# A change to a kernel

A Trainium2 kernel in Tile. Each change is traced through the code before it is run; then its result is given, and at the end why.

## The inputs

From the reference program:

~~~python
D_MODEL = 2048
BATCH = 1
SEQ = 256
DEPTH = 1
N_HEADS = 16
HEAD_DIM = 128
ATT_WIDTH = N_HEADS * HEAD_DIM
MOBA_BLOCK = 256
MOBA_TOPK = 3
QUERY_CHUNK = 32
LRU_WIDTH = D_MODEL
LRU_BLOCKS = 16
LRU_BLOCK_W = LRU_WIDTH // LRU_BLOCKS
CONV_WIDTH = 4
LRU_C = 8.0
D_FF = int(math.ceil(8 * D_MODEL / 3 / 256)) * 256
IN_COLS = 3 * ATT_WIDTH + 2 * LRU_WIDTH + 2 * D_MODEL
SPLIT_POINTS = (ATT_WIDTH, 2 * ATT_WIDTH, 3 * ATT_WIDTH,
                3 * ATT_WIDTH + LRU_WIDTH, 3 * ATT_WIDTH + 2 * LRU_WIDTH,
                3 * ATT_WIDTH + 2 * LRU_WIDTH + D_MODEL)
EPS = 1e-6
NEG_INF = -1e30
kernel_name = "moba_rglru_gated_hybrid"
_drawn_inputs = setup_inputs
def setup_inputs(seed: int = 0) -> dict:
    key = jax.random.key(seed)
    ks = jax.random.split(key, 20)
    L = DEPTH
    nrm = lambda k, shape, fan_in: jax.random.normal(k, shape, jnp.float32) * fan_in ** -0.5
    u = jax.random.uniform(ks[11], (L, LRU_WIDTH), jnp.float32, minval=0.9, maxval=0.999)
    a0 = u ** (1.0 / LRU_C)
    lam = jnp.log(a0) - jnp.log1p(-a0)
    return {
        "x": jax.random.normal(ks[0], (BATCH, SEQ, D_MODEL), jnp.float32),
        "norm1_w": 1.0 + 0.05 * jax.random.normal(ks[1], (L, D_MODEL), jnp.float32),
        "w_in": nrm(ks[2], (L, D_MODEL, IN_COLS), D_MODEL),
        "q_norm_w": 1.0 + 0.05 * jax.random.normal(ks[3], (L, HEAD_DIM), jnp.float32),
        "k_norm_w": 1.0 + 0.05 * jax.random.normal(ks[4], (L, HEAD_DIM), jnp.float32),
        "conv_w": nrm(ks[5], (L, CONV_WIDTH, LRU_WIDTH), CONV_WIDTH),
        "conv_b": 0.01 * jax.random.normal(ks[6], (L, LRU_WIDTH), jnp.float32),
        "w_rg_a": nrm(ks[7], (L, LRU_BLOCKS, LRU_BLOCK_W, LRU_BLOCK_W), LRU_BLOCK_W),
        "b_rg_a": 0.01 * jax.random.normal(ks[8], (L, LRU_WIDTH), jnp.float32),
        "w_rg_x": nrm(ks[9], (L, LRU_BLOCKS, LRU_BLOCK_W, LRU_BLOCK_W), LRU_BLOCK_W),
        "b_rg_x": 0.01 * jax.random.normal(ks[10], (L, LRU_WIDTH), jnp.float32),
        "lru_lambda": lam,
        "w_proj_attn": nrm(ks[12], (L, ATT_WIDTH, D_MODEL), ATT_WIDTH),
        "w_proj_lru": nrm(ks[13], (L, LRU_WIDTH, D_MODEL), LRU_WIDTH),
        "w_out": nrm(ks[14], (L, D_MODEL, D_MODEL), D_MODEL),
        "norm2_w": 1.0 + 0.05 * jax.random.normal(ks[15], (L, D_MODEL), jnp.float32),
        "w_ffn_gate": nrm(ks[16], (L, D_MODEL, D_FF), D_MODEL),
        "w_ffn_up": nrm(ks[17], (L, D_MODEL, D_FF), D_MODEL),
        "w_ffn_down": nrm(ks[18], (L, D_FF, D_MODEL), D_FF),
    }
def setup_inputs(seed=0):
    import zlib
    import numpy as np
    out = dict(_drawn_inputs(seed))
    spreads = {}
    factors = {'q_norm_w': 7.271, 'k_norm_w': 7.168, 'conv_b': 3.803, 'b_rg_a': 64.0, 'b_rg_x': 64.0}
    for name, (base, spread) in spreads.items():
        noise = np.random.default_rng([zlib.crc32(name.encode()), seed]).standard_normal(out[name].shape)
        drawn = base * np.exp(spread * noise) if base else spread * noise
        out[name] = __import__('jax').numpy.asarray(drawn.astype(out[name].dtype))
    for name, factor in factors.items():
        out[name] = (out[name] * factor).astype(out[name].dtype)
    return out
~~~

## The kernel

This version passes the check below.

~~~python
import math
from contextlib import ExitStack
import numpy as np
import concourse.bass as bass
import concourse.tile as tile
from concourse import mybir
from concourse._compat import with_exitstack
F32 = mybir.dt.float32
F32R = mybir.dt.float32r
AF = mybir.ActivationFunctionType
OP = mybir.AluOpType
AX = mybir.AxisListType
P = 128
D = 2048
T = 256
H = 16
HD = 128
DFF = 5632
EPS = 1e-6
CB = 512
KT = 4
NB = D // CB
NF = DFF // CB
SCALE = HD ** -0.5
MASKED = 1e30
V_N1, V_N2, V_CW, V_CB, V_BA, V_BX, V_LAM = 0, 16, 32, 96, 112, 128, 144
V_QN, V_KN = 160, 161
NV = 162
@with_exitstack
def layer(ctx: ExitStack, tc: tile.TileContext, x, xT, vecs, w_in, w_rg_a, w_rg_x,
          w_pa, w_pl, w_out, w_g, w_u, w_d, out):
    nc = tc.nc
    pe, act, dve, pool, sync = nc.tensor, nc.scalar, nc.vector, nc.gpsimd, nc.sync
    const = ctx.enter_context(tc.tile_pool(name="const", bufs=1))
    wp = ctx.enter_context(tc.tile_pool(name="wp", bufs=1))
    arena = ctx.enter_context(tc.tile_pool(name="arena", bufs=1))
    tmp = ctx.enter_context(tc.tile_pool(name="tmp", bufs=1))
    small = ctx.enter_context(tc.tile_pool(name="small", bufs=2))
    dram = ctx.enter_context(tc.tile_pool(name="dram", bufs=1, space=bass.MemoryType.DRAM))
    psum = ctx.enter_context(tc.tile_pool(name="psum", bufs=2, space=bass.MemoryType.PSUM))
    ctx.enter_context(tc.manual_schedule())
    x_rows = x.rearrange("(h p) n -> p h n", p=P)
    xT_rows = xT.rearrange("(k p) t -> p k t", p=P)
    out_rows = out.rearrange("(h p) n -> p h n", p=P)
    pieces = []
    def block_pieces(w, col, nk):
        for k in range(0, nk, KT):
            pieces.append((w, k, col))
    plan = []
    def block(kind, j, w, col, nk):
        plan.append((kind, j, len(pieces), nk // KT))
        block_pieces(w, col, nk)
    for b in range(NB):
        for n, kind in enumerate("qkv"):
            block(kind, b, w_in, n * D + b * CB, D // P)
    for j in range(NB):
        block("ga", j, w_in, 5 * D + j * CB, D // P)
    for j in range(NB):
        block("pa", j, w_pa, j * CB, D // P)
    for b in range(NB):
        block("xr", b, w_in, 3 * D + b * CB, D // P)
        block("yr", b, w_in, 4 * D + b * CB, D // P)
        block("gl", b, w_in, 6 * D + b * CB, D // P)
    for j in range(NB):
        block("pl", j, w_pl, j * CB, D // P)
    for j in range(NB):
        block("wo", j, w_out, j * CB, D // P)
    for j in range(NF):
        block("fg", j, w_g, j * CB, D // P)
        block("fu", j, w_u, j * CB, D // P)
    for j in range(NB):
        block("fd", j, w_d, j * CB, DFF // P)
    raw, parts = {}, {}
    def load(n):
        if n >= len(pieces):
            return
        w, k, c = pieces[n]
        raw[n] = wp.tile([P, KT, CB], F32, name="w_raw", bufs=4)
        src = w[k * P:(k + KT) * P, c:c + CB].rearrange("(k p) n -> p k n", p=P)
        if n == 0:
            return src
        if n > 1:
            sync.dma_start(raw[n], src)
        else:
            for s in range(0, KT, 2):
                sync.dma_start(raw[n][:, s:s + 2], src[:, s:s + 2])
    def halves_of(r, hi, lo):
        act.activation(hi, r, AF.Copy)
        dve.tensor_tensor(lo, r, hi.bitcast(F32), op=OP.subtract)
    def split(n, step=2):
        if n >= len(pieces):
            return
        parts[n] = []
        for s in range(2):
            r = raw[n][:, 2 * s:2 * s + 2, :]
            hi = wp.tile([P, 2, CB], F32R, name="w_hi", bufs=4)
            lo = wp.tile([P, 2, CB], F32R, name="w_lo", bufs=4)
            parts[n].append((hi, lo))
            if step == 2:
                halves_of(r, hi, lo)
        if step == 2:
            del raw[n]
    first = const.tile([P, 1], F32, name="first")
    dve.memset(first, 1.0)
    act.activation(first, first, AF.Copy, scale=first)
    vec = const.tile([P, NV], F32, name="vec")
    sync.dma_start(vec, vecs)
    def v(base, k=0):
        return vec[:, base + k:base + k + 1]
    def act_block(tag, name):
        return arena.tile([P, 2, KT, T], F32R, name=name, tag=tag)
    hT = [act_block(f"h{c}", "hT") for c in range(NB)]
    xc = [tmp.tile([P, KT, T], F32, name="xc", tag=f"t{c}") for c in range(NB)]
    def load_x(c):
        sync.dma_start(xc[c], xT_rows[:, c * KT:(c + 1) * KT, :])
    def scaled_part(dst, src, base, c, k):
        s = v(base, c * KT + k)
        act.activation(dst[:, 0, k, :], src[:, k, :], AF.Copy, scale=s)
        dve.scalar_tensor_tensor(dst[:, 1, k, :], src[:, k, :], s, dst[:, 0, k, :].bitcast(F32),
                                 op0=OP.mult, op1=OP.subtract)
    def scaled_parts(dst, src, base, c):
        for k in range(KT):
            scaled_part(dst, src, base, c, k)
    src0 = load(0)
    for k in range(KT):
        sync.dma_start(xc[0][:, k], xT_rows[:, k, :])
        sync.dma_start(raw[0][:, k], src0[:, k])
    load_x(1)
    load(1)
    load_x(2)
    load(2)
    load_x(3)
    split(0, 1)
    for k in range(KT):
        scaled_part(hT[0], xc[0], V_N1, 0, k)
        hi, lo = parts[0][k // 2]
        halves_of(raw[0][:, k], hi[:, k % 2], lo[:, k % 2])
    del raw[0]
    ones = const.tile([P, P], F32, name="ones")
    ident = const.tile([P, P], F32, name="ident")
    dist = const.tile([P, 3 * P], F32, name="dist")
    mhalf = const.tile([P, 16], F32, name="mhalf")
    pool.memset(ones, 1.0)
    pool.memset(mhalf, -0.5)
    pool.affine_select(ident, ones, pattern=[[-1, P]], base=0, channel_multiplier=1,
                       compare_op=OP.is_equal, fill=0.0)
    pool.iota(dist[:, :P], pattern=[[-1, P]], base=0, channel_multiplier=1,
              allow_small_or_imprecise_dtypes=True)
    pool.iota(dist[:, P:], pattern=[[-1, 2 * P]], base=P, channel_multiplier=1,
              allow_small_or_imprecise_dtypes=True)
    pool.affine_select(dist[:, :P], dist[:, :P], pattern=[[-1, P]], base=0, channel_multiplier=1,
                       compare_op=OP.is_ge, fill=MASKED)
    pool.affine_select(dist[:, P:], dist[:, P:], pattern=[[-1, 2 * P]], base=P, channel_multiplier=1,
                       compare_op=OP.is_ge, fill=MASKED)
    def rsqrt_mean(name, ss, n, width, where=small):
        r = where.tile([P, width], F32, name=name)
        pool.tensor_scalar(r, ss, 1.0 / n, EPS, op0=OP.mult, op1=OP.add)
        pool.tensor_tensor(r, r, mhalf[:, :width], op=OP.pow)
        return r
    st = {}
    def rows_of(r):
        box = const.tile([P, T], F32, name="rb")
        def on_pe():
            t = aux()
            for h in range(2):
                pe.transpose(t[:, h * P:(h + 1) * P], r[:, h:h + 1].to_broadcast([P, P]), ident)
            later(1, lambda: act.activation(box, t[:, :T], AF.Copy))
        later(1, on_pe, True)
        return box
    def square(c, src, tags, name):
        if c == 0:
            st["sq"] = feat_tile(tags[0], "sq", tags[2])
            act.activation(st["sq"], src, AF.Square)
        else:
            q = feat_tile(tags[1], "sqj", tags[2])
            act.activation(q, src, AF.Square)
            dve.tensor_tensor(st["sq"], st["sq"], q, op=OP.add)
        if c == NB - 1:
            norm(name)
    def norm(name):
        sq = st["sq"]
        dve.tensor_tensor(sq[:, 0:2], sq[:, 0:2], sq[:, 2:4], op=OP.add)
        dve.tensor_tensor(sq[:, 0], sq[:, 0], sq[:, 1], op=OP.add)
        def sums():
            t = aux()
            for h in range(2):
                pe.matmul(t[:, h:h + 1], sq[:, 0, h * P:(h + 1) * P], ones[:, 0:1], start=True, stop=True,
                          skip_group_check=True)
            def after():
                ss = const.tile([P, 2], F32, name="ss" + name)
                act.activation(ss, t[:, 0:2], AF.Copy)
                st["rstd" + name] = rsqrt_mean("rstd" + name, ss, D, 2, const)
                st["rb" + name] = rows_of(st["rstd" + name])
            later(1, after)
        later(1, sums, True)
    cpos = const.tile([P, 16], F32, name="cpos")
    cneg = const.tile([P, 16], F32, name="cneg")
    def softplus_consts():
        lam = vec[:, V_LAM:V_LAM + 16]
        a, e, z, z2, q = (const.tile([P, 16], F32, name=f"sp{i}") for i in range(5))
        dve.tensor_scalar(a, lam, -1.0, None, op0=OP.mult)
        dve.tensor_tensor(e, a, lam, op=OP.max)
        act.activation(e, e, AF.Exp, scale=-1.0)
        dve.tensor_scalar(z, e, 2.0, None, op0=OP.add)
        dve.reciprocal(z, z)
        dve.tensor_tensor(z, z, e, op=OP.mult)
        dve.tensor_tensor(z2, z, z, op=OP.mult)
        dve.tensor_scalar(q, z2, 1.0 / 19, None, op0=OP.mult)
        for n in (17, 15, 13, 11, 9, 7, 5, 3):
            dve.scalar_tensor_tensor(q, q, 1.0 / n, z2, op0=OP.add, op1=OP.mult)
        dve.scalar_tensor_tensor(q, q, 1.0, z, op0=OP.add, op1=OP.mult)
        dve.tensor_scalar(a, a, 0.0, None, op0=OP.max)
        dve.scalar_tensor_tensor(a, q, 2.0, a, op0=OP.mult, op1=OP.add)
        dve.tensor_scalar(cpos, a, 8.0, None, op0=OP.mult)
        dve.tensor_scalar(cneg, a, -8.0, None, op0=OP.mult)
    tasks = []
    now = [0]
    order = [0]
    def later(delay, fn, on_pe=False):
        order[0] += 1
        tasks.append((now[0] + delay, order[0], on_pe, fn))
    def run_due():
        due = sorted(t for t in tasks if t[0] <= now[0] and not t[2])
        for t in due:
            tasks.remove(t)
            t[3]()
        due = sorted(t for t in tasks if t[0] <= now[0] and t[2])
        if due:
            tasks.remove(due[0])
            due[0][3]()
    def aux():
        return psum.tile([P, 2 * CB], F32, name="aux", tag="aux", bufs=1)
    def transposed(src):
        t = aux()
        tv = t.rearrange("p (k h t) -> p k h t", k=KT, h=2)
        for k in range(KT):
            for h in range(2):
                pe.transpose(tv[:, k, h, :], src[:, h, k * P:(k + 1) * P], ident)
        return t
    def parts_of(dst, src):
        act.activation(dst[:, 0], src, AF.Copy)
        later(1, lambda: dve.tensor_tensor(dst[:, 1], src, dst[:, 0].bitcast(F32), op=OP.subtract))
    def gather(acc, dst, then):
        def half(g):
            d = dst[:, 2 * g:2 * g + 2]
            act.activation(d, acc[g][:, :, 1, :], AF.Copy)
            dve.tensor_tensor(d, acc[g][:, :, 0, :], d, op=OP.add)
        later(0, lambda: half(0))
        later(1, lambda: (half(1), then()))
    def half_tile(tag, name, pool_=None, **kw):
        return (pool_ or tmp).tile([P, 2, CB], F32, name=name, tag=tag, **kw)
    def rows(r):
        return r[:, None, :].to_broadcast([P, KT, T])
    def feat(t):
        return t.rearrange("p (k t) -> p k t", k=KT)
    def feat_tile(tag, name, pool_=None):
        return (pool_ or tmp).tile([P, KT, T], F32, name=name, tag=tag)
    attT, lruT, merged, h2T, mid = [], [], [], [], []
    heads = {}
    def qk_done(kind, b, acc):
        def evac():
            s = half_tile("t0" if kind == "q" else "t1", kind + "s")
            for h in range(2):
                act.activation(s[:, h], acc[:, h], AF.Copy, scale=st["rstd1"][:, h:h + 1])
            sq = half_tile("m8", "sq", arena)
            dve.tensor_tensor(sq, s, s, op=OP.mult)
            ss = small.tile([P, 8], F32, name="ss")
            dve.tensor_reduce(ss, sq.rearrange("p h (n d) -> p (h n) d", d=HD), axis=AX.X, op=OP.add)
            r = rsqrt_mean("rq", ss, HD, 8)
            def scale():
                sv = s.rearrange("p h (n d) -> p (h n) d", d=HD)
                dve.tensor_tensor(sv, sv, r[:, :, None].to_broadcast([P, 8, HD]), op=OP.mult)
                def on_pe():
                    t = transposed(s)
                    def after():
                        d = arena.tile([P, KT, T], F32, name=kind + "T", tag="m4" if kind == "q" else "m5")
                        act.activation(d.rearrange("p k t -> p (k t)"), t, AF.Copy,
                                       scale=v(V_QN if kind == "q" else V_KN))
                        heads[kind, b] = d
                        if kind == "k":
                            scores(b)
                    later(1, after)
                later(1, on_pe, True)
            later(1, scale)
        later(3 if kind == "q" and b == 0 else 1, evac)
    def v_done(b, acc):
        def evac():
            s = half_tile(f"m{9 + b % 2}", "vs", arena)
            for h in range(2):
                act.activation(s[:, h], acc[:, h], AF.Copy, scale=st["rstd1"][:, h:h + 1])
            heads["v", b] = s
        later(1, evac)
    def scores(b):
        box = {}
        def on_pe(pair):
            qT, kT = heads["q", b], heads["k", b]
            t = aux().rearrange("p (a n) -> p a n", a=2)
            for a in range(2):
                hd = 2 * pair + a
                pe.matmul(t[:, a, :P], qT[:, hd, :P], kT[:, hd, :P], start=True, stop=True)
                pe.matmul(t[:, a, P:3 * P], qT[:, hd, P:], kT[:, hd, :], start=True, stop=True,
                          skip_group_check=True)
            def after():
                if pair == 0:
                    box["z"] = arena.tile([P, KT, 3 * P], F32, name="z", tag="m6")
                z = box["z"]
                for a in range(2):
                    hd = 2 * pair + a
                    slope = 2.0 ** (-8.0 * (KT * b + hd + 1) / H)
                    dve.scalar_tensor_tensor(z[:, hd], dist, -slope / SCALE, t[:, a, :3 * P],
                                             op0=OP.mult, op1=OP.add)
                if pair == 1:
                    mx = small.tile([P, 2, KT], F32, name="mx")
                    dve.tensor_reduce(mx[:, 0], z[:, :, :P], axis=AX.X, op=OP.max)
                    dve.tensor_reduce(mx[:, 1], z[:, :, P:], axis=AX.X, op=OP.max)
                    dve.tensor_scalar(mx, mx, -SCALE, None, op0=OP.mult)
                    later(1, lambda: exps(z, mx))
            later(1, after)
        def exps(z, mx):
            sums = small.tile([P, 2, KT], F32, name="sums")
            for hd in range(KT):
                for h, sl in ((0, slice(0, P)), (1, slice(P, 3 * P))):
                    act.activation(z[:, hd, sl], z[:, hd, sl], AF.Exp, bias=mx[:, h, hd:hd + 1],
                                   scale=SCALE, accum_out=sums[:, h, hd:hd + 1])
            later(1, lambda: normal(z, sums))
        def normal(z, sums):
            dve.reciprocal(sums, sums)
            for hd in range(KT):
                for h, sl in ((0, slice(0, P)), (1, slice(P, 3 * P))):
                    dve.tensor_scalar(z[:, hd, sl], z[:, hd, sl], sums[:, h, hd:hd + 1], None, op0=OP.mult)
            later(1, lambda: turn(z, 0), True)
            later(1, lambda: turn(z, 1), True)
        def turn(z, pair):
            t = aux().rearrange("p (a n) -> p a n", a=2)
            for a in range(2):
                hd = 2 * pair + a
                pe.transpose(t[:, a, :P], z[:, hd, :P], ident)
                pe.transpose(t[:, a, P:2 * P], z[:, hd, P:2 * P], ident)
                pe.transpose(t[:, a, 2 * P:3 * P], z[:, hd, 2 * P:], ident)
            def after():
                if pair == 0:
                    box["pT"] = arena.tile([P, KT, 3 * P], F32, name="pT", tag="m7")
                act.activation(box["pT"][:, 2 * pair:2 * pair + 2], t[:, :, :3 * P], AF.Copy)
                if pair == 1:
                    later(0, values, True)
            later(1, after)
        def values():
            pT, vs = box["pT"], heads["v", b]
            t = aux()
            tv = t.rearrange("p (k t) -> p k t", k=KT)
            for hd in range(KT):
                c = slice(hd * HD, (hd + 1) * HD)
                pe.matmul(tv[:, hd, :], vs[:, 0, c], pT[:, hd, :T], start=True, stop=False,
                          skip_group_check=True)
                pe.matmul(tv[:, hd, P:], vs[:, 1, c], pT[:, hd, T:], start=False, stop=True,
                          skip_group_check=True)
            def after():
                d = act_block(f"m{b}", "attT")
                parts_of(d, tv)
                attT.append(d)
            later(1, after)
        later(1, lambda: on_pe(0), True)
        later(1, lambda: on_pe(1), True)
    sg = {}
    def gate_of(s, delay=1):
        dve.tensor_tensor(s, s, rows(st["rb1"]), op=OP.mult)
        later(delay, lambda: act.activation(s, s, AF.Sigmoid))
    def gate_of(s, acc):
        for h in range(2):
            act.activation(s[:, h], acc[:, h], AF.Sigmoid, scale=st["rstd1"][:, h:h + 1])
    def ga_done(j, acc):
        if j % 2 == 0:
            sg["pair"] = arena.tile([P, 2, 2, CB], F32, name="s", tag=f"m{8 + j // 2}")
        sg[j] = sg["pair"][:, j % 2]
        later(0, lambda: gate_of(sg[j], acc))
    def pa_done(j, acc):
        later(0, lambda: dve.tensor_tensor(sg[j], acc, sg[j], op=OP.mult))
    def gl_done(j, acc):
        if j < 2:
            s = (lru["u"], lru["h"])[j][:, 1].rearrange("p k t -> p (k t)")
            s = s.rearrange("p (h n) -> p h n", h=2)
        else:
            s = half_tile(f"t{2 * j - 3}", "sl")
        sg["l", j] = s
        later(0, lambda: gate_of(s, acc))
    def pl_done(j, acc):
        t = half_tile(f"t{j % 2 * 2}", "pl")
        def evac():
            dve.tensor_tensor(t, acc, sg["l", j], op=OP.mult)
            dve.tensor_tensor(t, t, sg[j], op=OP.add)
            later(1, turn, True)
        def turn():
            merged.append(act_block(f"m{j}", "merged"))
            a = transposed(t).rearrange("p (k t) -> p k t", k=KT)
            later(1, lambda: halves_of(a, merged[j][:, 0], merged[j][:, 1]))
        later(0, evac)
    lru = {}
    def xr_done(b, acc):
        wg = tmp.tile([P, 2, KT, P], F32, name="wg", tag="t0")
        for i, w in enumerate((w_rg_a, w_rg_x)):
            sync.dma_start(wg[:, i], w[KT * b:KT * b + KT].rearrange("n c d -> c n d"))
        if b == 0:
            lru["u"] = arena.tile([P, 2, KT, T], F32, name="u", tag="m0")
            lru["h"] = arena.tile([P, 2, KT, T], F32, name="hs", tag="m10")
        u, hs = lru["u"][:, 0], lru["h"][:, 0]
        xp = arena.tile([P, KT, T + 4], F32, name="xp", tag="m3")
        dve.memset(xp[:, :, 0:3], 0.0)
        xv = xp[:, :, 3:T + 3]
        def scaled():
            dve.tensor_tensor(xv, xv, rows(st["rb1"]), op=OP.mult)
            conv(0)
            later(1, lambda: conv(1))
        def conv(g):
            for n in (2 * g, 2 * g + 1):
                f = KT * b + n
                dve.tensor_scalar(u[:, n], xp[:, n, 0:T], v(V_CW, f), v(V_CB, f), op0=OP.mult, op1=OP.add)
                for k in range(1, 4):
                    dve.scalar_tensor_tensor(u[:, n], xp[:, n, k:k + T], v(V_CW + 16 * k, f), u[:, n],
                                             op0=OP.mult, op1=OP.add)
            if g == 1:
                later(1, lambda: gate(0), True)
                later(1, lambda: gate(1), True)
        def gate(i):
            t = aux()
            for n in range(KT):
                pe.matmul(t[:, n * T:(n + 1) * T], wg[:, i, n, :], u[:, n, :], start=True, stop=True,
                          skip_group_check=True)
            def after():
                if i == 0:
                    lru["g"] = arena.tile([P, 2, KT, T], F32, name="ri", tag="m1")
                g = lru["g"]
                for n in range(KT):
                    act.activation(g[:, i, n], t[:, n * T:(n + 1) * T], AF.Sigmoid,
                                   bias=v((V_BA, V_BX)[i], KT * b + n))
                if i == 1:
                    later(1, lambda: decay(g))
            later(1, after)
        def decay(g):
            at = arena.tile([P, 2, KT, T], F32, name="at", tag="m2")
            for n in range(KT):
                f = KT * b + n
                act.activation(at[:, 0, n], g[:, 0, n], AF.Exp, scale=cneg[:, f:f + 1])
                act.activation(at[:, 1, n], g[:, 0, n], AF.Tanh, scale=cpos[:, f:f + 1])
            later(1, lambda: factor(g, at))
        def factor(g, at):
            dve.tensor_tensor(g[:, 0], at[:, 0], at[:, 0], op=OP.mult)
            dve.scalar_tensor_tensor(at[:, 1], g[:, 0], 1.0, at[:, 1], op0=OP.add, op1=OP.mult)
            dve.tensor_tensor(u, u, g[:, 1], op=OP.mult)
            later(1, lambda: act.activation(at[:, 1], at[:, 1], AF.Sqrt))
            later(2, lambda: scan(at))
        def scan(at):
            dve.tensor_tensor(u, u, at[:, 1], op=OP.mult)
            for n in range(KT):
                dve.tensor_tensor_scan(hs[:, n], at[:, 0, n], u[:, n], 0.0, OP.mult, OP.add)
        gather(acc, xv, scaled)
    def yr_done(b, acc):
        s = feat_tile("t2", "yr")
        def then():
            dve.tensor_tensor(s, s, rows(st["rb1"]), op=OP.mult)
            later(2, lambda: act.activation(s, s, AF.Gelu_apprx_tanh))
            later(5, product)
        def product():
            dve.tensor_tensor(s, s, lru["h"][:, 0], op=OP.mult)
            lruT.append(act_block(f"m{4 + b}", "lruT"))
            later(1, lambda: halves_of(s, lruT[b][:, 0], lruT[b][:, 1]))
        gather(acc, s, then)
    x1d = dram.tile([P, NB, 2, CB], F32, name="x1d")
    ss2 = const.tile([P, 2, NB], F32, name="ss2")
    res = {}
    def residual(j, src):
        res[j] = half_tile(f"t{j % 2}", "xb")
        sync.dma_start(res[j], src)
    def wo_done(j, acc):
        xb = res[j]
        def evac():
            dve.tensor_tensor(xb, acc, xb, op=OP.add)
            pool.dma_start(x1d[:, j], xb)
            later(1, turn, True)
        def turn():
            a = transposed(xb).rearrange("p (k t) -> p k t", k=KT)
            def after():
                h2T.append(act_block(f"h{j}", "h2T"))
                scaled_parts(h2T[j], a, V_N2, j)
                later(1, squares)
            later(1, after)
        def squares():
            q = half_tile("t2", "sqj")
            for h in range(2):
                act.activation(q[:, h], xb[:, h], AF.Square, accum_out=ss2[:, h, j:j + 1])
            if j == NB - 1:
                s = const.tile([P, 2], F32, name="ss2s")
                dve.tensor_reduce(s, ss2, axis=AX.X, op=OP.add)
                st["rstd2"] = rsqrt_mean("rstd2", s, D, 2, const)
        later(0, evac)
    ff = {}
    def fg_done(j, acc):
        g = half_tile(f"t{j % 2}", "fg")
        def evac():
            s = half_tile("t2", "fs")
            for h in range(2):
                r = st["rstd2"][:, h:h + 1]
                act.activation(s[:, h], acc[:, h], AF.Sigmoid, scale=r)
                dve.scalar_tensor_tensor(g[:, h], acc[:, h], r, s[:, h], op0=OP.mult, op1=OP.mult)
            ff[j] = g
        later(0, evac)
    def fu_done(j, acc):
        u = half_tile("t3", "fu")
        def evac():
            for h in range(2):
                dve.scalar_tensor_tensor(u[:, h], acc[:, h], st["rstd2"][:, h:h + 1], ff[j][:, h],
                                         op0=OP.mult, op1=OP.mult)
            later(1, turn, True)
        def turn():
            mid.append(act_block(f"m{j}", "mid"))
            a = transposed(u).rearrange("p (k t) -> p k t", k=KT)
            later(1, lambda: halves_of(a, mid[j][:, 0], mid[j][:, 1]))
        later(0, evac)
    def fd_done(j, acc):
        xb = res[j]
        def evac():
            dve.tensor_tensor(xb, acc, xb, op=OP.add)
            sync.dma_start(out_rows[:, :, j * CB:(j + 1) * CB], xb)
        later(0, evac)
    def last_evac(acc, h):
        xb = res[NB - 1]
        for g in range(2):
            c = slice(g * CB // 2, (g + 1) * CB // 2)
            dve.tensor_tensor(xb[:, h, c], acc[:, h, c], xb[:, h, c], op=OP.add)
            (sync, act)[g].dma_start(out_rows[:, h, (NB - 1) * CB + c.start:(NB - 1) * CB + c.stop], xb[:, h, c])
    left = {"pa": attT, "pl": lruT, "wo": merged, "fg": h2T, "fu": h2T, "fd": mid}
    done = {"q": lambda b, a: qk_done("q", b, a), "k": lambda b, a: qk_done("k", b, a), "v": v_done,
            "ga": ga_done, "pa": pa_done, "xr": xr_done, "yr": yr_done, "gl": gl_done, "pl": pl_done,
            "wo": wo_done, "fg": fg_done, "fu": fu_done, "fd": fd_done}
    def tokens_first(acc, a, n, first, last, hs=range(2)):
        for k in range(KT):
            hi, lo = (p[:, k % 2, :] for p in parts[n][k // 2])
            for h in hs:
                ah, al = (a[:, s, k, h * P:(h + 1) * P] for s in range(2))
                o = acc[:, h, :]
                pe.matmul(o, ah, hi, start=(first and k == 0), stop=False)
                pe.matmul(o, ah, lo, start=False, stop=False)
                pe.matmul(o, al, hi, start=False, stop=(last and k == KT - 1))
    def features_first(acc, a, n, first, last):
        for g in range(2):
            for k in range(KT):
                for f in (2 * g, 2 * g + 1):
                    hi, lo = (p[:, k % 2, f * P:(f + 1) * P] for p in parts[n][k // 2])
                    o = acc[g][:, f % 2]
                    start, stop = first and k == 0, last and k == KT - 1
                    pe.matmul(o, hi, a[:, :, k, :], start=start, stop=False, skip_group_check=True)
                    pe.matmul(o[:, 0, :], lo, a[:, 0, k, :], start=False, stop=stop, skip_group_check=True)
    for kind, j, n0, count in plan:
        rows_first = kind not in ("xr", "yr")
        if rows_first:
            acc = psum.tile([P, 2, CB], F32, name="acc", tag="acc", bufs=3)
        else:
            acc = [psum.tile([P, 2, 2, T], F32, name="acc", tag="acc", bufs=3) for g in range(2)]
        src = left.get(kind, hT)
        for i in range(count):
            n = n0 + i
            load(n + 3)
            if 0 < n + 1 < NB:
                scaled_parts(hT[n + 1], xc[n + 1], V_N1, n + 1)
            split(n + 1)
            first, last = i == 0, i == count - 1
            if i == count - 2 and kind == "wo":
                residual(j, x_rows[:, :, j * CB:(j + 1) * CB])
            if i == count - 2 and kind == "fd":
                residual(j, x1d[:, j])
            if n == len(pieces) - 1:
                for h in range(2):
                    tokens_first(acc, src[i], n, first, last, [h])
                    last_evac(acc, h)
                break
            if rows_first:
                tokens_first(acc, src[i], n, first, last)
            else:
                features_first(acc, src[i], n, first, last)
            del parts[n]
            if n < NB:
                square(n, xc[n], ("m8", "m9", arena), "1")
            if n == 48:
                softplus_consts()
            if last:
                done[kind](j, acc)
            run_due()
            now[0] += 1
    while tasks:
        run_due()
        now[0] += 1
_INS = ["x", "xT", "vecs", "w_in", "w_rg_a", "w_rg_x", "w_proj_attn", "w_proj_lru", "w_out",
        "w_ffn_gate", "w_ffn_up", "w_ffn_down"]
def kernel(**inputs):
    import concourse.bacc as bacc
    from concourse.bass_utils import run_bass_kernel_spmd
    a = {k: np.asarray(v) for k, v in inputs.items()}
    def cols(v):
        return v.reshape(-1, P).T
    given = {
        "x": a["x"][0],
        "xT": a["x"][0].T,
        "vecs": np.concatenate(
            [cols(a["norm1_w"][0]), cols(a["norm2_w"][0])]
            + [cols(a["conv_w"][0, k]) for k in range(4)]
            + [cols(a[k][0]) for k in ("conv_b", "b_rg_a", "b_rg_x", "lru_lambda", "q_norm_w", "k_norm_w")],
            axis=1),
    }
    for k in _INS[3:]:
        given[k] = a[k][0]
    nc = bacc.Bacc("TRN2", target_bir_lowering=False, num_devices=1)
    arrays, args = {}, []
    for name in _INS:
        arr = np.ascontiguousarray(given[name])
        arrays[f"in_{name}"] = arr
        args.append(nc.dram_tensor(f"in_{name}", arr.shape, mybir.dt.from_np(arr.dtype), kind="ExternalInput").ap())
    args.append(nc.dram_tensor("out_0", (T, D), F32, kind="ExternalOutput").ap())
    with tile.TileContext(nc) as tc:
        layer(tc, *args)
    r = run_bass_kernel_spmd(nc, [arrays], core_ids=[0])
    return np.ascontiguousarray(r.results[0]["out_0"]).reshape(1, T, D)
~~~

## The check

Each version is built for the chip and then run in the instruction-level simulator with its race detector on. The run must end, and the outputs must be finite and agree with the reference within bounds. A version can fail by a data race, a semaphore race, a deadlock, NaN or inf, wrong values, a read of memory that it has not written, or a refusal by the build. The simulator fills memory that was never written with NaN and refuses most reads of bytes that still belong to an earlier tile. Tile gives a tile its slot at its first write; tiles of one tag take their slots in the order in which the code first writes them, while other ready work may be reordered; a deadlock over slots is found when the kernel is built.

## Change 1, to the kernel above

~~~diff
--- before.py
+++ after.py
@@ -23,6 +23,7 @@
 NF = DFF // CB
 SCALE = HD ** -0.5
 MASKED = 1e30
+SEVEN = (0, 2, 4, 6, 8)
 V_N1, V_N2, V_CW, V_CB, V_BA, V_BX, V_LAM = 0, 16, 32, 96, 112, 128, 144
 V_QN, V_KN = 160, 161
 NV = 162
@@ -68,8 +69,12 @@
     for j in range(NF):
         block("fg", j, w_g, j * CB, D // P)
         block("fu", j, w_u, j * CB, D // P)
-    for j in range(NB):
-        block("fd", j, w_d, j * CB, DFF // P)
+    steps = [[1, 0, 3, 2, 5, 4, 7, 6, 9, 8, 10], list(range(NF))]
+    down0 = len(pieces)
+    for g in range(2):
+        for j in steps[g]:
+            for c in range(2):
+                pieces.append((w_d, j * KT, (2 * g + c) * CB))
     raw, parts = {}, {}
     def load(n):
         if n >= len(pieces):
@@ -465,10 +470,11 @@
             later(1, lambda: halves_of(s, lruT[b][:, 0], lruT[b][:, 1]))
         gather(acc, s, then)
     x1d = dram.tile([P, NB, 2, CB], F32, name="x1d")
+    cd = dram.tile([P, len(SEVEN), 2, 4, 2, P], F32, name="cd")
     ss2 = const.tile([P, 2, NB], F32, name="ss2")
     res = {}
-    def residual(j, src):
-        res[j] = half_tile(f"t{j % 2}", "xb")
+    def residual(j, src, tag):
+        res[j] = half_tile(tag, "xb")
         sync.dma_start(res[j], src)
     def wo_done(j, acc):
         xb = res[j]
@@ -513,24 +519,167 @@
         def turn():
             mid.append(act_block(f"m{j}", "mid"))
             a = transposed(u).rearrange("p (k t) -> p k t", k=KT)
-            later(1, lambda: halves_of(a, mid[j][:, 0], mid[j][:, 1]))
+            def after():
+                halves_of(a, mid[j][:, 0], mid[j][:, 1])
+                if j in SEVEN:
+                    combos(a)
+            later(1, after)
+        def combos(a):
+            t = arena.tile([P, 4, 2, P], F32, name="cs", tag="m9")
+            c = arena.tile([P, 2, 4, 2, P], F32R, name="cp", tag="m10")
+            q = [[a[:, 2 * g:2 * g + 2, h * P:(h + 1) * P] for g in range(2)] for h in range(2)]
+            act.activation(t[:, 3], q[1][0], AF.Copy)
+            dve.tensor_tensor(t[:, 0], t[:, 3], q[1][1], op=OP.subtract)
+            dve.tensor_tensor(t[:, 1], t[:, 0], q[0][0], op=OP.subtract)
+            dve.tensor_tensor(t[:, 2], q[0][0], t[:, 3], op=OP.subtract)
+            dve.tensor_tensor(t[:, 3], q[0][1], t[:, 1], op=OP.add)
+            halves_of(t, c[:, 0], c[:, 1])
+            pool.dma_start(cd[:, SEVEN.index(j)], c.bitcast(F32))
         later(0, evac)
-    def fd_done(j, acc):
-        xb = res[j]
-        def evac():
-            dve.tensor_tensor(xb, acc, xb, op=OP.add)
-            sync.dma_start(out_rows[:, :, j * CB:(j + 1) * CB], xb)
-        later(0, evac)
-    def last_evac(acc, h):
-        xb = res[NB - 1]
+    M1, P5, M7, M6, M2, P4, M3, E = range(8)
+    def down():
+        forms = []
+        used = set()
+        bank, xs = {}, {}
+        def new_banks(g):
+            for two in ((M2, P4), (M3, E), (M1, P5)):
+                t = psum.tile([P, 2, CB], F32, name="acc", tag="acc", bufs=3)
+                bank[g, two[0]], bank[g, two[1]] = t[:, 0], t[:, 1]
+        def aux_banks(g):
+            t = aux().rearrange("p (a n) -> p a n", a=2)
+            bank[g, M7], bank[g, M6] = t[:, 0], t[:, 1]
+        def load_x(g):
+            for c in range(2):
+                residual(2 * g + c, x1d[:, 2 * g + c], f"t{2 * g + c}")
+        def x_of(g, h, c):
+            return res[2 * g + c][:, h]
+        combo = {}
+        def load_combo(n):
+            seq = [(g, j) for g in range(2) for j in steps[g] if j in SEVEN]
+            if n < len(seq):
+                t = arena.tile([P, 2, 4, 2, P], F32R, name="cp", tag=f"h{n % 3}")
+                pool.dma_start(t.bitcast(F32), cd[:, SEVEN.index(seq[n][1])])
+                combo[seq[n]] = t
+        def quarter(j, h, f):
+            return lambda p, k: mid[j][:, p, 2 * f + k, h * P:(h + 1) * P]
+        def sum_of(g, j, n):
+            return lambda p, k: combo[g, j][:, p, n, k]
+        box = {}
+        seven_count = [0]
         for g in range(2):
-            c = slice(g * CB // 2, (g + 1) * CB // 2)
-            dve.tensor_tensor(xb[:, h, c], acc[:, h, c], xb[:, h, c], op=OP.add)
-            (sync, act)[g].dma_start(out_rows[:, h, (NB - 1) * CB + c.start:(NB - 1) * CB + c.stop], xb[:, h, c])
-    left = {"pa": attT, "pl": lruT, "wo": merged, "fg": h2T, "fu": h2T, "fd": mid}
+            for s, j in enumerate(steps[g]):
+                n = down0 + 2 * (g * NF + s)
+                def q(r, c, n=n):
+                    return raw[n + c][:, 2 * r:2 * r + 2, :]
+                if j in SEVEN:
+                    def sum1(q=q):
+                        box["e"] = arena.tile([P, 2, CB], F32, name="e", tag="h3")
+                        dve.tensor_tensor(box["e"], q(0, 0), q(0, 1), op=OP.add)
+                    def sum2(q=q):
+                        dve.tensor_tensor(q(0, 1), q(0, 1), q(1, 1), op=OP.add)
+                    def sum3(q=q):
+                        dve.tensor_tensor(q(0, 0), q(0, 0), q(0, 1), op=OP.add)
+                    def sum4(q=q):
+                        dve.tensor_tensor(box["e"], q(1, 0), q(0, 0), op=OP.add)
+                    f = [[None, lambda q=q: q(0, 0), [(M1, quarter(j, 0, 0))]],
+                         [sum1, lambda: box["e"], [(P5, sum_of(g, j, 0))]],
+                         [sum2, lambda q=q: q(0, 1), [(M7, sum_of(g, j, 2))]],
+                         [sum3, lambda q=q: q(0, 0), [(M6, sum_of(g, j, 1))]],
+                         [None, lambda q=q: q(1, 0), [(M2, quarter(j, 0, 1))]],
+                         [sum4, lambda: box["e"], [(P4, quarter(j, 1, 1))]],
+                         [None, lambda q=q: q(1, 1), [(M3, sum_of(g, j, 3))]]]
+                else:
+                    f = [[None, lambda q=q, r=r, c=c: q(r, c),
+                          [((M2, M3)[c], quarter(j, 0, r)), ((P4, E)[c], quarter(j, 1, r))]]
+                         for c in range(2) for r in range(2)]
+                for x in f:
+                    forms.append([g, s, j, *x, x is f[0], x is f[-1]])
+        def ahead(i):
+            if i < len(forms) and forms[i][3]:
+                forms[i][3]()
+        split_of = {}
+        def split_form(i):
+            if i >= len(forms):
+                return
+            g, s, j, _, w, _, is_first, is_last = forms[i]
+            ahead(i + 1)
+            hi = wp.tile([P, 2, CB], F32R, name="w_hi", bufs=4)
+            lo = wp.tile([P, 2, CB], F32R, name="w_lo", bufs=4)
+            halves_of(w(), hi, lo)
+            split_of[i] = (hi, lo)
+            if is_last:
+                n = down0 + 2 * (g * NF + s)
+                load(n + 4)
+                load(n + 5)
+        def products(i):
+            g, s, j, _, _, prods, is_first, is_last = forms[i]
+            hi, lo = split_of.pop(i)
+            for m, left in prods:
+                o = bank[g, m]
+                for k in range(2):
+                    ah, al = left(0, k), left(1, k)
+                    start = (g, m) not in used
+                    used.add((g, m))
+                    pe.matmul(o, ah, hi[:, k], start=start, stop=False, skip_group_check=True)
+                    pe.matmul(o, ah, lo[:, k], start=False, stop=False, skip_group_check=True)
+                    pe.matmul(o, al, hi[:, k], start=False, stop=False, skip_group_check=True)
+        def tt(o, a, b, op=OP.add):
+            dve.tensor_tensor(o, a, b, op=op)
+        def combine(g):
+            b = {m: bank[g, m] for m in range(8)}
+            x11, x12, x21, x22 = (x_of(g, h, c) for h in range(2) for c in range(2))
+            t = arena.tile([P, 2, CB], F32, name="u23", tag="h3")
+            m1, u = t[:, 0], t[:, 1]
+            act.activation(m1, b[M1], AF.Copy)
+            tt(u, b[M6], m1)
+            tt(x12, b[P5], x12)
+            tt(x22, b[P5], x22)
+            tt(x12, x12, u, OP.subtract)
+            tt(u, b[M7], u)
+            tt(x11, x11, m1)
+            tt(x21, x21, u)
+            tt(x22, x22, u, OP.subtract)
+        def finish(g, which):
+            for n, (m, h, c) in enumerate(which):
+                x = x_of(g, h, c)
+                tt(x, bank[g, m], x)
+                (sync if n % 2 == 0 else act).dma_start(
+                    out_rows[:, h, (2 * g + c) * CB:(2 * g + c + 1) * CB], x)
+        last_seven = [max(s for s, j in enumerate(steps[g]) if j in SEVEN) for g in range(2)]
+        state = {"split": 0}
+        def advance(upto):
+            while state["split"] <= upto:
+                split_form(state["split"])
+                state["split"] += 1
+        advance(1)
+        yield
+        for i in range(len(forms)):
+            g, s, j, _, _, _, is_first, is_last = forms[i]
+            if is_first and s == 0:
+                new_banks(g)
+            if is_first and s == 1 - g:
+                aux_banks(g)
+            if i == 0:
+                for n in range(3):
+                    load_combo(n)
+            if is_first and g == 0 and s in (2, 6):
+                load_x(s // 6)
+            advance(i + 3)
+            products(i)
+            if is_last and j in SEVEN:
+                seven_count[0] += 1
+                load_combo(seven_count[0] + 2)
+            if is_last and s == last_seven[g]:
+                combine(g)
+            yield
+            if g == 1 and s == NF - 1 and i == len(forms) - 3:
+                finish(1, [(M2, 0, 0), (P4, 1, 0)])
+            if s == NF - 1 and is_last:
+                finish(g, ([] if g else [(M2, 0, 0), (P4, 1, 0)]) + [(M3, 0, 1), (E, 1, 1)])
+    left = {"pa": attT, "pl": lruT, "wo": merged, "fg": h2T, "fu": h2T}
     done = {"q": lambda b, a: qk_done("q", b, a), "k": lambda b, a: qk_done("k", b, a), "v": v_done,
             "ga": ga_done, "pa": pa_done, "xr": xr_done, "yr": yr_done, "gl": gl_done, "pl": pl_done,
-            "wo": wo_done, "fg": fg_done, "fu": fu_done, "fd": fd_done}
+            "wo": wo_done, "fg": fg_done, "fu": fu_done}
     def tokens_first(acc, a, n, first, last, hs=range(2)):
         for k in range(KT):
             hi, lo = (p[:, k % 2, :] for p in parts[n][k // 2])
@@ -561,17 +710,14 @@
             load(n + 3)
             if 0 < n + 1 < NB:
                 scaled_parts(hT[n + 1], xc[n + 1], V_N1, n + 1)
-            split(n + 1)
+            if n + 1 < down0:
+                split(n + 1)
+            else:
+                last_stage = down()
+                next(last_stage)
             first, last = i == 0, i == count - 1
             if i == count - 2 and kind == "wo":
-                residual(j, x_rows[:, :, j * CB:(j + 1) * CB])
-            if i == count - 2 and kind == "fd":
-                residual(j, x1d[:, j])
-            if n == len(pieces) - 1:
-                for h in range(2):
-                    tokens_first(acc, src[i], n, first, last, [h])
-                    last_evac(acc, h)
-                break
+                residual(j, x_rows[:, :, j * CB:(j + 1) * CB], f"t{j % 2}")
             if rows_first:
                 tokens_first(acc, src[i], n, first, last)
             else:
@@ -585,6 +731,10 @@
                 done[kind](j, acc)
             run_due()
             now[0] += 1
+    load(down0 + 3)
+    for _ in last_stage:
+        run_due()
+        now[0] += 1
     while tasks:
         run_due()
         now[0] += 1
~~~

### Trace

1. Hunks in order.
 - `SEVEN = (0, 2, 4, 6, 8)` is a new constant.
 - The `fd` blocks leave `plan`; 2×11×2 = 44 pieces of `w_d` are appended from `down0`.
 - `cd` is a new DRAM tile, and `residual` takes a tag.
 - `fu_done` gains `combos`, with tiles on m9 and m10 and a pool-queue DMA to `cd`.
 - `fd_done` and `last_evac` are replaced by the generator `down()`, which uses psum tags acc and aux, w_hi/w_lo, w_raw, h0–h3 and t0–t3.
 - The main loop starts the generator at n = `down0 - 1`, and a tail loop drives it.

2. Is the algebra right? Write A[h][f] for the left quarters and B[r][c] for the weights.
 - `combos` gives t0 = A21−A22, t1 = t0−A11, t2 = A11−A21, t3 = A12+t1. The copy of A21 in t3 is read by t0 and t2 before t3 is overwritten.
 - The weight forms are e = B11+B12 (P5·t0), B12+B22 (M7·t2), B11+B12+B22 (M6·t1), B21 plus that (P4·A22), and B22 (M3·t3).
 - P5−M6−M1+M3 = −(A21−A22)B22 + A11B12 + A11B22 + t3·B22 = A11B12 + A12B22, which is C12.
 - M6+M1+M7+P4 leaves A21B11 + A22B21, which is C21. P5−M6−M1−M7 leaves A21B12 + A22B22, which is C22. M1+M2 is C11.
 - `combine` subtracts `u` from x12 before adding M7, and uses the larger `u` for x21 and x22.
 The signs agree.

3. Plain steps (odd j, and 10): M2 and P4 take column block 0; M3 and E take block 1. `finish` adds M2→(0,0), P4→(1,0), M3→(0,1), E→(1,1). These are the same positions as in step 2, so both kinds of step may share accumulators.

4. In-place weight sums. `split_form(i)` calls `ahead(i + 1)` before `halves_of`.
 - Form 0: sum1 reads B11 and B12, then B11 is split.
 - Form 1: sum2 overwrites B12, after sum1 read it; e is split.
 - Form 2: sum3 overwrites B11, already split at form 0; the new B12 is split.
 - Form 3 splits the new B11. Form 4: sum4 rewrites e, already split at form 1, and B21 is split.
 - Form 5 splits e. Form 6 splits B22, never modified.
 The first form of every step has None as its sum, so crossing a step does nothing early.

5. Raw slots (4).
 - The last main trip loads `down0+2`; `load(down0 + 3)` follows the loop, and its slot was held by piece `down0-1`, already split.
 - Generator trip i=0 splits forms 2 and 3. Form 3 ends step 0 and loads `down0+4` and `down0+5` into the slots of `down0` and `down0+1`, both fully read by then.
 - Trip i=1 splits form 4 and runs sum1 on pieces +2 and +3, both already loaded.
 - At the end `load` returns for n ≥ len(pieces).

6. w_hi/w_lo slots (4 each). The final main trip holds 2 pairs for piece `down0-1` and `advance(1)` takes 2. At i=0, forms 2 and 3 take the slots whose matmuls were just issued. In general `advance(i + 3)` holds i..i+3, four pairs, and the pair replaced belongs to i−1, whose products precede it. No cycle arises.

7. PSUM: acc is 3 tiles × 2 banks and aux is 2 banks, 8 in all.
 - `new_banks(0)` comes after `fu` 10's evacuation, run by `run_due` in the last main trip.
 - Could `aux_banks(0)` collide with the last transpose? That `turn` runs after trip 0 and its reader after trip 1; `aux_banks(0)` is at s=1, trip 4. No.
 - For g=1, `combine(0)` at s=9 has read M1, P5, M6 and M7, and `finish(0)` is issued after the yield at s=10, before `new_banks(1)`. First writes in g=1 start with M1, whose predecessors are all released by earlier code.

8. Accumulation flags: each product has its own 2 KiB bank, and `start = (g, m) not in used` is true once. The Trainium skill's PSUM page says `first_mm` clears only that bank, so neighbours keep their bits. No matmul sets `stop`. Does the later read suffer? The same page says `last_mm` has no observable effect, and every call carries `skip_group_check=True`. The PSUM rules therefore give no failure.

9. Tags m9 and m10. `cs` is 4·2·128·4 = 4096 bytes and `cp` is 8192 bytes; m tiles are already 8192. Earlier owners (the gate pair on m9, `hs` on m10) were last read by `pl_done`. Combos for j=8 precede `mid[9]` and `mid[10]`; the m10 reuse waits for the DMA into `cd` through the tile dependency.

10. Tags h0–h3. `load_combo(0..2)` is issued at i=0, after the last `fu` products read h2T. Afterwards `load_combo(seven_count + 2)` reuses h{n%3} after the products of n−3. `seq` order 0,2,4,6,8 matches both `steps` lists. On h3, `u23` is allocated at `combine(0)`, when forms at most three ahead belong to plain j=10, so no live `e` is displaced. At `combine(1)` the next step is plain j=9.

11. Residuals: `load_x(0)` at s=2 uses t0 and t1, `load_x(1)` at s=6 uses t2 and t3. The last fg/fu readers are issued by trip 0. `x1d` was written on the pool queue and is tracked as before. All loads precede `combine`.

12. Operands. Each DVE op in `combos` and `combine` has one PSUM input and one SBUF input, or SBUF only, within the rule of one PSUM tensor input. The largest pattern has three free dims and is contiguous. `c.bitcast(F32)` to F32 `cd`, and back into `t.bitcast(F32)`, makes no cast and keeps the bits already rounded by `halves_of`. Does the builder demand that an F32R matmul operand come from an F32R-writing instruction? The Trainium skill does not say, and no printed line decides it; this remains the open risk.

13. Ends. `mid[10]` is appended after trip 0 and read at step 10. `finish(1, M2/P4)` is at i = len−3, the form r=1, c=0, which is the last product into those banks. M3 and E follow at the last form. All four column blocks and both halves are stored. `forms` rows have 8 entries, as unpacked.

14. Weighing: no fault follows from the printed lines. The riskiest new access is the matmul on `combo`, refilled by DMA through `cd`; the bytes are written by `pool.dma_start(t.bitcast(F32), ...)` before `products` reads them. Extra rounding from the sums is of fp32 order because hi and lo are both kept. The forecast is a pass, with a build refusal of the bitcast path as the main alternative.

Verdict before the run: it passes the check (chance of passing: 77 in 100).

### Result

The version passed the check. It also gave the right result on a Trainium2 chip.

## Why change 1 passed

A near version deadlocked:

~~~text
DeadlockException: Deadlock detected!
Tile xb_10668 (needed by I-10669, InstDMACopy from kernel.py::478) is waiting for a slot of tag 't0' of pool 'tmp' (bufs=1); all of that tag's slots are held by xb_10366.
Tile cp_10968 (needed by I-10969, InstDMACopy from kernel.py::561) is waiting for a slot of tag 'h1' of pool 'arena' (bufs=1); all of that tag's slots are held by cp_10517.
If the tiles on a line above must be live at the same time, raise bufs= for their tag or give some of them another tag.
  line 767, in kernel: with tile.TileContext(nc) as tc:
~~~

From that version to this one:

~~~diff
--- before.py
+++ after.py
@@ -474,6 +474,6 @@
     ss2 = const.tile([P, 2, NB], F32, name="ss2")
     res = {}
-    def residual(j, src):
-        res[j] = half_tile(f"t{j % 2}", "xb")
+    def residual(j, src, tag):
+        res[j] = half_tile(tag, "xb")
         sync.dma_start(res[j], src)
     def wo_done(j, acc):
@@ -551,5 +551,5 @@
         def load_x(g):
             for c in range(2):
-                residual(2 * g + c, x1d[:, 2 * g + c])
+                residual(2 * g + c, x1d[:, 2 * g + c], f"t{2 * g + c}")
         def x_of(g, h, c):
             return res[2 * g + c][:, h]
@@ -718,5 +718,5 @@
             first, last = i == 0, i == count - 1
             if i == count - 2 and kind == "wo":
-                residual(j, x_rows[:, :, j * CB:(j + 1) * CB])
+                residual(j, x_rows[:, :, j * CB:(j + 1) * CB], f"t{j % 2}")
             if rows_first:
                 tokens_first(acc, src[i], n, first, last)
~~~

The place most easily broken is the life of the four residual tiles. `load_x(0)` runs at s=2, `load_x(1)` at s=6, yet `finish(0, ...)` reads `res[0]` and `res[1]` only after s=10. All four are therefore live together, and `tmp` has `bufs=1`. `residual(2 * g + c, x1d[:, 2 * g + c], f"t{2 * g + c}")` gives them t0, t1, t2 and t3. The t2 and t3 tiles of the fg/fu stage have had their last readers issued by then.

In the near version `half_tile(f"t{j % 2}", "xb")` sent block 2 to t0, still held by block 0: the message's xb_10668 waiting on xb_10366. The residual load sits on the sync queue, and so do the later weight loads. Steps 8 to 10, which come before `finish(0, ...)`, thus need weights queued behind a load that waits for `finish(0, ...)`.

The second line is likely the same cycle: cp_10517 would be combination 4 (j = 8, read at s=9) and cp_10968 combination 7, both on `h{n % 3}` = h1. The message names no stalled weight load, so that link is likely. The deciding rule, that one slot cannot hold two live tiles, comes from the message; the lifetimes come from the code. The near version was refused while building, so nothing of it reached a chip.

The trace in hindsight. Forecast right; Step 11 came closest: it lists t0, t1 for `load_x(0)` and t2, t3 for `load_x(1)`, and recounting s=2 and s=6 confirms it. It did not say that block 0 stays live until `finish(0, ...)` after s=10, which makes four slots necessary (here four tags, as `tmp` has `bufs=1`). Steps 5 and 10 correctly counted the raw and h slots that the near version's stall would have starved. Step 12 left open whether a matmul may take F32R bytes brought by DMA through `bitcast(F32)`, and step 14 called this the main alternative; the build accepted it, the simulator passed it and the chip gave the right result.

To carry over. When a change prefetches a second group of tiles before the first group's last read, check that each live tile has its own tag or slot, and whether a load waiting for a slot sits ahead, on its DMA queue, of loads which that last read needs.
